# A change to a kernel

A Trainium2 kernel in raw Bass. Each change is traced through the code before it is run; then its result is given, and at the end why.

## The inputs

From the reference program:

~~~python
D_MODEL = 1024
BATCH = 1
SEQ = 1024
DEPTH = 1
N_META = 16
HGRN_HEAD_V = 128
HGRN_WIDTH = D_MODEL // 2
HGRN_HEADS = HGRN_WIDTH // HGRN_HEAD_V
HGRN_EXPAND = 128
HGRN_KDIM = HGRN_HEADS * HGRN_EXPAND
CHUNK = 64
POOL_WINDOWS = (2, 4, 8, 16)
POOL_GROUPS = len(POOL_WINDOWS)
POOL_WIDTH = D_MODEL // 2
POOL_GROUP_DIM = POOL_WIDTH // POOL_GROUPS
D_FF = 2816
CONV_WIDTH = 3
EPS = 1e-6
LOG_FLOOR = 1e-30
SPLITS = (HGRN_KDIM, HGRN_KDIM, HGRN_WIDTH, HGRN_WIDTH, POOL_WIDTH, D_MODEL, D_MODEL)
IN_COLS = sum(SPLITS)
ATT_HEADS = 8
ATT_KV_HEADS = 2
ATT_HEAD_DIM = 64
ATT_GROUP = ATT_HEADS // ATT_KV_HEADS
WINDOW = 128
BLOCK = 128
ML_HEADS = 4
ML_HEAD_DIM = 128
ML_CHUNK = 64
CONV_WIDTH_2 = 4
MEM_LEN = 256
X_HEADS = 4
X_HEAD_DIM = 128
N_GROUPS = 4
EXPERTS_PER_GROUP = 8
N_EXPERTS = N_GROUPS * EXPERTS_PER_GROUP
TOP_K = 2
D_EXPERT = 512
MOE_BLOCK = 128
ATT_Q = ATT_HEADS * ATT_HEAD_DIM
ATT_KV = ATT_KV_HEADS * ATT_HEAD_DIM
ML_W = ML_HEADS * ML_HEAD_DIM
def setup_inputs(seed=0):
    out = dict(first_inputs(seed))
    for name, value in second_inputs(seed + 1).items():
        if name != "x":
            out[name + "_2"] = value
    return out
def setup_inputs(seed=0):
    import zlib
    import numpy as np
    out = dict(_drawn_inputs(seed))
    spreads = {}
    factors = {'ffn_conv_b': 3.187,
     'conv_b_2': 7.349,
     'att_sinks_2': 3.051,
     'norm_att_out_2': 5.505,
     'norm_ml_out_2': 5.01,
     'norm_cross_2': 8.0,
     'norm_mem_2': 8.0,
     'norm_ffn_2': 4.099,
     'b_router_group_2': 5.819,
     'b_router_expert_2': 6.589,
     'norm_final_2': 2.815}
    for name, (base, spread) in spreads.items():
        noise = np.random.default_rng([zlib.crc32(name.encode()), seed]).standard_normal(out[name].shape)
        drawn = base * np.exp(spread * noise) if base else spread * noise
        out[name] = __import__('jax').numpy.asarray(drawn.astype(out[name].dtype))
    for name, factor in factors.items():
        out[name] = (out[name] * factor).astype(out[name].dtype)
    return out
~~~

## The kernel

This version passes the check below. Parts that the changes do not touch are left out, as marked.

~~~python
from contextlib import ExitStack
import concourse.bass as bass
from concourse import mybir
F32 = mybir.dt.float32
F32R = mybir.dt.float32r
I32 = mybir.dt.int32
U32 = mybir.dt.uint32
ALU = mybir.AluOpType
ACT = mybir.ActivationFunctionType
AX = mybir.AxisListType
ds = bass.ds
P = 128
D = 1024
KD = D // P
SEQ = 1024
META = 16
HEAD = P - META
WIDE = SEQ + P
CHUNKS = WIDE // P
# ... lines 20 to 39 left out
QH, DH = 8, 64
WIN = 128
# ... lines 42 to 50 left out
ROUTER = NG + NE
# ... lines 52 to 57 left out
def buffer(ctx, nc, name, shape, dt=F32, side="left"):
    return ctx.enter_context(nc.sbuf_tensor(name, shape, dt, side=side))
# ... lines 60 to 122 left out
def stage_load(nc, ctx, A, K, bank, h0, u, h0_dram, v_d, raw, w_in, early):
# ... lines 124 to 135 left out
    with ExitStack() as inner:
# ... lines 137 to 164 left out
        def _(sp):
# ... lines 166 to 169 left out
            def store(g):
                sp.wait_ge(low_kept, 2 * g + 3)
                sp.wait_ge(high_kept, 2 * g + 3)
                cols = slice(META + 2 * g * P if g else 0, META + (2 * g + 2) * P)
# ... lines 174 to 182 left out
            sp.dma_start(gain[:, :], A["mix_norm_pre"].to_broadcast([P, D])).then_inc(gain_in, 16)
# ... lines 184 to 189 left out
            for name, source, n in VECS:
                a = A[source]
                c = VEC[name]
                if name == "norm_att":
                    for e in range(2):
                        sp.dma_start(rows[c % P:c % P + n, c // P, e * DH:(e + 1) * DH],
                                     a[:, e * n * DH:(e + 1) * n * DH].rearrange("o (j d) -> (o j) d", d=DH)).then_inc(rows_in, 16)
# ... lines 197 to 257 left out
        def _(pe):
# ... lines 259 to 275 left out
            def values(c):
                at = 0 if c == 0 else META + (c - 1) * P
                part = slice(at, at + size(c))
# ... lines 279 to 523 left out
def stage_recur(nc, ctx, A, K, bank, u, q_d, k_d, lf_d, v_d, o, sig_d, pool_d, raw, wh, wl, pool_rows, proj):
    (lf0, lf1, qk0, qk1, v0, v1, summed, subbed, exped, scaled, scored, picked, turned, kd_kept, added, state_made, o_mm, o_kept,
     cleared) = sems(
        ctx, nc, "h", "lf0 lf1 qk0 qk1 v0 v1 summed subbed exped scaled scored picked turned kd_kept added state_made o_mm o_kept cleared")
# ... lines 528 to 538 left out
    with ExitStack() as inner:
# ... lines 540 to 563 left out
        def head(h):
            return slice(h * P, (h + 1) * P)
        @block.sync
        def _(sp):
# ... lines 568 to 575 left out
            def chunk(c):
                if c >= 2:
                    sp.wait_ge(o_mm, c - 1)
                sp.dma_start(kc[:, c % 2, :], k_d[c].rearrange("p h t -> p (h t)")).then_inc(qk_in[c % 2], 16)
                sp.dma_start(qc[:, c % 2, :], q_d[c].rearrange("p h t -> p (h t)")).then_inc(qk_in[c % 2], 16)
                sp.dma_start(vc[:, c % 2, :], v_d[c]).then_inc(v_in[c % 2], 16)
# ... lines 582 to 590 left out
            chunk(0)
            decays(1)
            chunk(1)
            weights(2)
            weights(3)
            for i in range(SLOTS):
# ... lines 597 to 599 left out
                if l == 0 and c and c + 1 < CHUNKS:
                    chunk(c + 1)
# ... lines 602 to 617 left out
        def _(pe):
# ... lines 619 to 627 left out
            def group(i):
# ... lines 629 to 639 left out
                m.then_inc(scored, 1)
# ... lines 641 to 670 left out
        def _(dve):
# ... lines 672 to 683 left out
            def differences(c, first, end):
# ... lines 685 to 689 left out
                for l in range(first, min(end, LEVELS)):
                    left, right = halves(b[:, :], l)
                    x_left, x_right = halves(x[:, s, l, :], l)
                    middle = left[:, :, (1 << l) - 1:1 << l].to_broadcast(list(left.shape))
                    dve.tensor_tensor(x_left, middle, left, ALU.subtract)
                    dve.tensor_tensor(x_right, right, middle, ALU.subtract)
                if end > LEVELS:
                    last = heads(b[:, :])[:, :, P - 1:P].to_broadcast([P, HALF, P])
# ... lines 698 to 711 left out
            def pick(i):
                c, l = divmod(i, GROUPS)
                dve.wait_ge(scored, i + 1)
                if i:
                    dve.wait_ge(picked, i)
                mask = level[:, l:l + 1, :].to_broadcast([P, HALF, P])
# ... lines 718 to 1108 left out
def stage_ffn(nc, ctx, A, K, bank, y, acc, h, h_store, u, inner_, raw, w_in, wh, wl, down_raw, down_in):
# ... lines 1110 to 1118 left out
    after = [vec[:, VEC["ffn_pre"] + k:VEC["ffn_pre"] + k + 1] for k in range(KD)]
    uh, ul = u
    with ExitStack() as inner:
# ... lines 1122 to 1151 left out
        def _(pe):
# ... lines 1153 to 1163 left out
            def first(e, splits, at, shift, k, done):
                for j, (c, w) in enumerate(splits):
                    out, cols = bank[at + j][:, 0:w], slice(shift + c, shift + c + w)
# ... lines 1167 to 1280 left out
def stage_down(nc, ctx, A, K, bank, hidden, y, acc, h, h_load, raw, w_in, wh, wl):
# ... lines 1282 to 1285 left out
    with ExitStack() as inner:
# ... lines 1287 to 1301 left out
        def _(pe):
            pe.sem_inc(used, 2)
            def step(half, k, s, first=False, last=False):
                pe.wait_ge(lo_made, ready(KF * half + k))
                for j in range(KD):
                    if first and half:
                        pe.wait_ge(kept, j + 1)
                    col = slice(j * P, (j + 1) * P)
# ... lines 1310 to 1386 left out
            act.preload_act_table_set(LN_EXP)
        @block.gpsimd
        def _(pool):
            for half in range(2):
                part = acc[:, half * BANK:(half + 1) * BANK]
                for j in range(KD):
                    n = KD * half + j
                    if n == 2 * KD - 1:
                        continue
                    pool.wait_ge(squared, n + 1)
                    if j == 0:
                        pool.tensor_copy(part, sqs[:, n % 4, :]).then_inc(added, 1)
                    else:
                        pool.wait_ge(added, n)
                        pool.tensor_tensor(part, part, sqs[:, n % 4, :], ALU.add).then_inc(added, 1)
AHEAD = 3
CT = 8
QTILE, KTILE, TILES2 = 8, 12, 13
GROUPS2 = (((640, 128), (2560, 264)), ((1792, 384),), ((2176, 384),))
WIDTHS2 = tuple(sum(n for _, n in g) for g in GROUPS2)
def stage_in2(nc, ctx, A, K, bank, y, h, h_store, u, qa, ka, va, qk, vm, og, cols, dist, sinks, rows_d):
    (gin0, gin1, w0, w1, misc, g_hi, g_lo, g_used, gmm, sig_made, g_kept, hi_made, lo_made, mm, taken, conv, conv_used, cleared,
     gates_made, rturned, act_rows, rows, aturned, cols_made, rows_out, made, logs, rstd_made, scaled, h_made, sq_made, sq_used, u_hi, u_lo, logs2,
     rstd2, turned2, rcol_made, stored) = sems(
        ctx, nc, "i", "gin0 gin1 w0 w1 misc g_hi g_lo g_used gmm sig_made g_kept hi_made lo_made mm taken conv conv_used cleared "
        "gates_made rturned act_rows rows aturned cols_made rows_out made logs rstd_made scaled h_made sq_made sq_used u_hi u_lo logs2 "
        "rstd2 turned2 rcol_made stored")
    g_in, w_in = (gin0, gin1), (w0, w1)
    ident, vec, reset, ones, eps = K["ident"], K["vec"], K["reset"], K["ones"], K["eps"]
    gain = [vec[:, VEC["ffn_post"] + k:VEC["ffn_post"] + k + 1] for k in range(KD)]
    into = [vec[:, VEC["norm_mix2"] + k:VEC["norm_mix2"] + k + 1] for k in range(KD)]
    EARLY = 6
    w = A["w_in_2"][0].rearrange("(k p) n -> p k n", p=P)
    cw, cb = VEC["conv_w2"], VEC["conv_b2"]
    LOADS = (16, 16, 32, 32, 48, 48, 64, 64, 96, 96, 128, 128, 144)
    HALF_IN = (32, 48, 64)
    uh, ul = u
    with ExitStack() as inner:
        raw = buffer(inner, nc, "i_raw", [P, KD * WIDTHS2[0]])
        wh = buffer(inner, nc, "i_w_hi", [P, KD * WIDTHS2[0]], F32R)
# ... lines 1427 to 1432 stand in the diff
        v_rows, q_rows = vm[0:ML_H, 0:4 * SEQ], qa[0:ML_H, :, :].rearrange("p k t -> p (k t)")
        gi, lf, m_, negm = (v_rows[:, j * SEQ:(j + 1) * SEQ] for j in range(4))
        b, a = (q_rows[:, j * SEQ:(j + 1) * SEQ] for j in range(2))
        row2 = q_rows[:, 2 * SEQ:4 * SEQ].rearrange("p (c r t) -> p c r t", r=2, t=P)
        v_heads = vm[:, :].rearrange("p (c h t) -> p c h t", c=NB, h=ML_H)
        rstd, token = va[:, 1:, :].rearrange("p c t -> p (c t)"), ka[:, P:P + SEQ]
        sq = [og[:, 2 * j:2 * j + 2, :].rearrange("p c t -> p (c t)") for j in range(2)]
        def wide_bank(i):
            return bank[4 + i % 2] if i >= NB else bank[(2 + i) % NB]
        def tile_bank(n, j):
            return bank[2 * ((n + 1) % 2) + j]
        def group(t, n):
            return t[:, 0:KD * WIDTHS2[n]].rearrange("p (k n) -> p k n", k=KD)
        def slot(t, n):
            return t[:, n % 2 * D:(n % 2 + 1) * D].rearrange("p (k n) -> p k n", k=KD)
        @block.sync
        def _(sp):
            def load_group(n):
                for h in range(2):
                    half, at = slice(4 * h, 4 * h + 4), 0
                    for c, size in GROUPS2[n]:
                        sp.dma_start(group(raw, n)[:, half, at:at + size], w[:, half, c:c + size]).then_inc(g_in[h], 16)
# ... lines 1455 to 1461 stand in the diff
            sp.wait_ge(g_lo, KD)
            for n in range(TILES2):
                if n >= 2:
                    sp.wait_ge(lo_made, n - 1)
                to = slot(raw, n)
                if n < QTILE:
                    sp.dma_start(to, w[:, :, 768 + n * P:768 + (n + 1) * P]).then_inc(w_in[n % 2], 16)
                elif n < KTILE:
                    for e in range(2):
                        c = (n - QTILE + 4 * e) * DH
                        sp.dma_start(to[:, :, e * DH:(e + 1) * DH], w[:, :, c:c + DH]).then_inc(w_in[n % 2], 16)
                else:
                    sp.dma_start(to, w[:, :, 4 * P:5 * P]).then_inc(w_in[n % 2], 16)
                if n == QTILE:
                    sp.wait_ge(rows, 12)
                    sp.dma_start(rows_d.rearrange("c r h t -> h c r t"), row2).then_inc(rows_out, 16)
            sp.wait_ge(lo_made, TILES2)
            load_group(1)
            sp.wait_ge(g_lo, 2 * KD)
            load_group(2)
            sp.wait_ge(rows_out, 16)
        @block.gpsimd
        def _(pool):
            pool.iota(dist[:, 1, :], [[-1, 2 * WIN]], base=WIN, channel_multiplier=1, allow_small_or_imprecise_dtypes=True).then_inc(made, 1)
            pool.wait_ge(made, 1)
            d = dist[:, 1, :]
            pool.affine_select(d, d, [[-1, 2 * WIN]], ALU.is_ge, -NEG, base=WIN, channel_multiplier=1).then_inc(made, 1)
            pool.wait_ge(made, 2)
            pool.affine_select(d, d, [[1, 2 * WIN]], ALU.is_gt, -NEG, base=0, channel_multiplier=-1).then_inc(made, 1)
            pool.wait_ge(made, 3)
            pool.affine_select(dist[:, 0, :], d, [[1, 2 * WIN]], ALU.is_ge, -NEG, base=-WIN, channel_multiplier=0)
        @block.tensor
        def _(pe):
            def wide(n, first=0):
                h, l = group(wh, n), group(wl, n)
                for c in range(first, NB):
                    i = NB * n + c
                    if NB <= i < NB + 2:
                        pe.wait_ge(sig_made, NB)
                    elif NB + 2 <= i < 2 * NB + 2:
# ... lines 1502 to 1629 left out
        def _(dve):
# ... lines 1631 to 1651 left out
            def take(n):
# ... lines 1653 to 1656 left out
                for j, (c, size) in enumerate(SEQS):
# ... lines 1658 to 1660 left out
                    elif n < KTILE:
                        x = dve.scalar_tensor_tensor(qa[:, n - QTILE, c:c + size], out, DH ** -0.5, factor, ALU.mult, ALU.mult)
                    else:
                        x = dve.tensor_tensor(ka[:, P + c:P + c + size], out, factor, ALU.mult)
# ... lines 1665 to 1675 left out
                    m.then_inc(conv if j < 3 else conv_used, 1)
            def rows_first():
                dve.wait_ge(rturned, 1)
                for j in range(2):
                    then(dve.tensor_copy(gi[:, j * BANK:(j + 1) * BANK], bank[4 + j][0:ML_H, :]))
                dve.wait_ge(act_rows, 4)
                for j in range(2):
                    half = slice(j * BANK, (j + 1) * BANK)
                    then(dve.scalar_tensor_tensor(lf[:, half], bank[6 + j][0:ML_H, :], 0.0, lf[:, half], ALU.min, ALU.subtract))
            def rows_second():
                then(dve.tensor_tensor_scan(m_, lf, gi, 0.0, ALU.add, ALU.max))
                for j in range(2):
                    half = slice(j * BANK, (j + 1) * BANK)
                    then(dve.tensor_tensor_scan(b[:, half], reset[0:ML_H, :], lf[:, half], 0.0, ALU.mult, ALU.add))
                then(dve.tensor_tensor(a, gi, b, ALU.subtract))
            def rows_third():
                b3, m3 = (x.rearrange("p (c t) -> p c t", t=P) for x in (b, m_))
                then(dve.tensor_tensor(row2[:, :, 0, :], b3, m3, ALU.subtract))
                then(dve.tensor_copy(row2[:, 0, 1, :], row2[:, 0, 0, :]))
                then(dve.tensor_tensor(row2[:, 1:, 1, :], row2[:, 1:, 0, :], m3[:, 0:NB - 1, P - 1:P].to_broadcast([ML_H, NB - 1, P]), ALU.add))
                then(dve.tensor_scalar(negm, m_, -1.0, None, ALU.mult))
            dve.memset(g[:, 0:AHEAD], 0.0).then_inc(cleared, 1)
            dve.memset(ka[:, 0:P], 0.0)
            dve.memset(va[:, 0, :], 0.0)
            dve.wait_ge(cleared, 1)
            dve.wait_ge(rstd_made, len(SEQS))
            scale(0)
            add(0)
            low_group(0, 0)
            for k in range(1, KD):
                scale(k)
                if k == 1:
                    low_stream(0)
                add(k)
                low_group(0, k)
                if k > 1:
                    low_stream(k - 1)
            low_stream(KD - 1)
            dve.wait_ge(turned2, 1)
            dve.tensor_copy(rcol[:, :], wide_bank(0)[:, BANK - NB:BANK]).then_inc(rcol_made, 1)
# ... lines 1716 to 1721 stand in the diff
            low(1)
            for n in range(QTILE):
                convolve(n)
                low(n + 2)
                if n == 0:
                    rows_first()
                elif n == 1:
                    rows_second()
                elif n == 2:
                    rows_third()
            dve.wait_ge(aturned, 1)
            dve.tensor_copy(cols[:, 0, :, :], bank[6][:, 0:NB * ML_H].rearrange("p (c h) -> p c h", h=ML_H)).then_inc(cols_made, 1)
            for n in range(QTILE, TILES2 - 2):
                take(n)
                low(n + 2)
            for n in range(TILES2 - 2, TILES2):
                take(n)
            for k in range(KD):
                low_group(1, k)
            for c in range(NB):
                dve.wait_ge(gmm, NB + c + 1)
                dve.tensor_scalar(v_heads[:, c, 0:3, 0:P], bank[4 + c % 2][:, 0:384].rearrange("p (h t) -> p h t", t=P), rcol[:, c:c + 1], None, ALU.mult).then_inc(g_kept, 1)
                if c == NB - 2:
                    for k in range(KD - 2):
                        low_group(2, k)
            for k in range(KD - 2, KD):
                low_group(2, k)
def stage_mixers(nc, ctx, A, K, bank, qa, ka, va, qk, vm, og, cols, dist, sinks, rows_d, mk, mv, mem_rows, w_in):
    (scored, logit, maxed, exped, root, turned, pt_kept, pvmm, small, spread, inverse_kept, scaled, sq_made, sums, logs, rstd_made, placed, v_wide) = sems(
        ctx, nc, "a", "scored logit maxed exped root turned pt_kept pvmm small spread inverse_kept scaled sq_made sums logs rstd_made placed v_wide")
    (bc0, bc1, rm_made, dec, gate_made, fmm, s_made, q_made, kt, kw_made, omm, den_made, hmade, umm, state,
     v_ones, hs_made, h2_made, hback, hb_kept, wexp) = sems(
        ctx, nc, "m", "bc0 bc1 rm_made dec gate_made fmm s_made q_made kt kw_made omm den_made hmade umm state v_ones "
        "hs_made h2_made hback hb_kept wexp")
    (mem_in, wk_in, wv0, wv1, mem_ss, mem_normed, mem_turned, mem_kept, kv_mm, kv_kept) = sems(
        ctx, nc, "e", "mem_in wk_in wv0 wv1 mem_ss mem_normed mem_turned mem_kept kv_mm kv_kept")
    bc_in = (bc0, bc1)
    w_kv = A["w_ckv_2"][0].rearrange("(k p) n -> p k n", p=P)
    MB = MEM // P
    ident, ones, vec, eps, causal = (K[n] for n in ("ident", "ones", "vec", "eps", "causal"))
    KEYS = 2 * WIN
    SC = P ** -0.5
    S, T = bank[0:2], bank[2:4]
    M, O, N, F = bank[4], bank[5], bank[6], bank[7]
    U = M
    LAST = NB - 1
    with ExitStack() as inner:
        lg = buffer(inner, nc, "logits", [P, 2, QH, KEYS])
        pt = buffer(inner, nc, "probs_t", [P, 2, QH, P])
        mx = buffer(inner, nc, "row_max", [P, 2, 3, QH])
        den = buffer(inner, nc, "row_den", [P, 2, 2, QH])
        vz = buffer(inner, nc, "values_wide", [P, CHUNKS, 2, P])
        att = buffer(inner, nc, "att_cols", [P, 2, QH * DH])
        inverse_row = buffer(inner, nc, "att_inverse", [P, QH * DH])
        att_sq = buffer(inner, nc, "att_squares", [P, QH * DH])
        att_r = buffer(inner, nc, "att_rstd", [P, P])
        bc = buffer(inner, nc, "m_rows", [P, 2, 2, BANK])
        sc = buffer(inner, nc, "m_s", [P, BANK])
        qw = buffer(inner, nc, "m_qw", [P, BANK])
        kw = buffer(inner, nc, "m_kw", [P, BANK])
        ws = buffer(inner, nc, "m_ws", [P, 2, ML_H])
        st = buffer(inner, nc, "m_c", [P, ML_H * VW])
        hr = buffer(inner, nc, "m_h", [P, BANK])
        h2 = buffer(inner, nc, "m_h_normed", [P, BANK])
        hd = buffer(inner, nc, "m_den", [P, 2, ML_H])
        hs = buffer(inner, nc, "m_ss", [P, 3, ML_H])
        mem_sums = buffer(inner, nc, "e_ss", [P, MB, 3])
        mt = buffer(inner, nc, "e_mem", [P, KD, MEM])
        wk = buffer(inner, nc, "e_wk", [P, KD, BANK])
        block = inner.enter_context(nc.Block())
        def heads(ap):
            return ap.rearrange("p (h t) -> p h t", t=P)
        def head(h):
            return slice(h * P, (h + 1) * P)
        def wide(h):
            return slice(h * VW, h * VW + P + 1)
        def result(h):
            return (O, N)[h // 2][:, h % 2 * VW:h % 2 * VW + P + 1]
        def change(h):
            return U[:, h * VW:h * VW + P + 1] if h < ML_H - 1 else N[:, 2 * VW:2 * VW + P + 1]
        def with_sum(c, h):
# ... lines 1803 to 1808 stand in the diff
                if c == 2:
                    sp.dma_start(mem_rows[:, :, :], A["mem_2"][0].rearrange("(b p) d -> p b d", p=P)).then_inc(mem_in, 16)
                    sp.dma_start(wk[:, :, :], w_kv[:, :, 0:BANK]).then_inc(wk_in, 16)
                if c == 4:
                    sp.wait_ge(kv_mm, 2)
                    sp.dma_start(wk[:, :, 0:MEM], w_kv[:, :, BANK:BANK + MEM]).then_inc(wv0, 16)
                if c == 6:
                    sp.wait_ge(kv_mm, 4)
                    sp.dma_start(wk[:, :, MEM:BANK], w_kv[:, :, BANK + MEM:2 * BANK]).then_inc(wv1, 16)
                    for n in range(2):
                        load_out2(sp, A, mem_rows[:, n, :], w_in[n], n + 4)
                if c >= 2:
                    sp.wait_ge(state, c)
                sp.dma_start(bc[:, c % 2, :, :], rows_d[c:c + 1, :, :, :].rearrange("a r h t -> a r (h t)").to_broadcast([P, 2, BANK])).then_inc(bc_in[c % 2], 16)
        @block.gpsimd
        def _(pool):
            ones_column = vm[:, :].rearrange("p (c h t) -> p c h t", c=NB, h=ML_H)[:, :, :, P:P + 1]
            pool.memset(ones_column, 1.0).then_inc(v_ones, 1)
            pool.memset(vz[:, :, :, :], 0.0).then_inc(v_wide, 1)
            pool.wait_ge(v_wide, 1)
            for kv in range(2):
                half = slice(kv * DH, (kv + 1) * DH)
                pool.tensor_copy(vz[:, :, kv, half], va[:, :, half]).then_inc(v_wide, 1)
        @block.tensor
        def _(pe):
            def scores(n, groups):
                for g in groups:
                    if g == 0 and n >= 2:
                        pe.wait_ge(inverse_kept, n - 1)
# ... lines 1838 to 1846 stand in the diff
                    pe.wait_ge(state, c + 1)
                for h in range(ML_H):
                    m = pe.matmul(M[:, head(h)], qk[:, 4 + h, chunk(c)], qk[:, h, chunk(c)], start=True, stop=True)
                m.then_inc(fmm, 1)
            def keys(c):
                if c:
                    pe.wait_ge(pt_kept, 4 * c)
                for h in range(ML_H):
                    m = pe.transpose(T[0][:, head(h)], qk[:, 4 + h, chunk(c)], ident[:, :])
                m.then_inc(kt, 1)
            def read(c):
                pe.wait_ge(s_made, c + 1)
                pe.wait_ge(q_made, c + 1)
                pe.wait_ge(state, c + 1)
                if c == 0:
                    pe.wait_ge(v_ones, 1)
                else:
                    pe.wait_ge(hmade, c)
                for h in range(ML_H):
                    pe.matmul(result(h), sc[:, head(h)], with_sum(c, h), start=True, stop=False)
                    m = pe.matmul(result(h), qw[:, head(h)], st[:, wide(h)], start=False, stop=True)
                m.then_inc(omm, 1)
            def memory_turn(j):
                pe.wait_ge(mem_normed, MB)
                if j:
                    pe.wait_ge(mem_kept, 2 * j)
                for r in range(2):
                    for b in range(MB):
                        m = pe.transpose(F[:, r * MEM + b * P:r * MEM + (b + 1) * P], mem_rows[:, b, (2 * j + r) * P:(2 * j + r + 1) * P], ident[:, :])
                m.then_inc(mem_turned, 1)
            def memory_project(j):
                pe.wait_ge(mem_kept, KD)
                pe.wait_ge(wk_in if j < 4 else (wv0, wv1)[(j - 4) // 2], 16)
                if j:
                    pe.wait_ge(kv_kept, j)
                if j >= 1:
                    pe.wait_ge(logs, j)
                for t in range(KD):
                    if j < 4:
                        m = pe.matmul(F[:, 0:MEM], wk[:, t, head(j)], mt[:, t, :], start=t == 0, stop=t == KD - 1)
                    else:
                        b, c = j % 2, (j - 4) // 2 * MEM
                        m = pe.matmul(F[:, 0:MEM], mt[:, t, b * P:(b + 1) * P], wk[:, t, c:c + MEM], start=t == 0, stop=t == KD - 1)
                m.then_inc(kv_mm, 1)
            def write(c):
                pe.wait_ge(kw_made, c + 1)
                for h in range(ML_H):
                    if h == ML_H - 1:
                        pe.wait_ge(hmade, c + 1)
                    m = pe.matmul(change(h), kw[:, head(h)], with_sum(c, h), start=True, stop=True)
                m.then_inc(umm, 1)
            def turn(n):
                for g in range(4):
                    if g == 0 and n:
                        pe.wait_ge(scaled, n)
                    if g == 1:
                        if n:
                            pe.wait_ge(hb_kept, n)
                        else:
                            pe.wait_ge(kw_made, 1)
                    if g >= 2:
                        pe.wait_ge(pt_kept, 4 * n + g - 1)
                    pe.wait_ge(exped, 8 * n + 2 * g + 2)
                    for r in range(4):
                        m = pe.transpose(T[1 - g % 2][:, r * P:(r + 1) * P], lg[:, n % 2, 2 * g + r // 2, (r % 2) * P:(r % 2 + 1) * P], ident[:, :])
                    m.then_inc(turned, 1)
            def weigh(n):
                if n == 0:
                    pe.wait_ge(v_wide, 3)
# ... lines 1916 to 1930 stand in the diff
                pe.wait_ge(sq_made, n + 1)
                pe.wait_ge(kv_kept, n + 1)
                for j in range(4):
                    m = pe.matmul(F[:, MEM:MEM + P], ones[:, :], att_sq[:, head(j)], start=j == 0, stop=j == 3)
                m.then_inc(sums, 1)
            def h_back(c):
                pe.wait_ge(h2_made, c + 1)
                if c < LAST:
                    pe.wait_ge(kw_made, c + 2)
                else:
                    pe.wait_ge(pt_kept, 4 * NB)
                for h in range(ML_H):
                    m = pe.transpose(T[0][:, head(h)], h2[:, head(h)], ident[:, :])
                m.then_inc(hback, 1)
            scores(0, range(4))
            decays(0)
            keys(0)
            for i in range(NB):
                if i:
                    h_back(i - 1)
                if i < LAST:
                    scores(i + 1, (0, 1))
                read(i)
                if i == 0:
                    memory_turn(0)
                    memory_turn(1)
                else:
                    memory_project(i - 1)
                write(i)
                if i < LAST:
                    scores(i + 1, (2, 3))
                if i == 0:
                    memory_turn(2)
                if i:
                    att_sums(i - 1)
                turn(i)
                if i < LAST:
                    keys(i + 1)
                weigh(i)
                spread_inverse(i)
                if i == 0:
                    memory_turn(3)
                if i < LAST:
                    decays(i + 1)
                else:
                    memory_project(i)
            h_back(LAST)
            att_sums(LAST)
        @block.vector
        def _(dve):
            def logits(n, groups):
                d = dist[:, 0 if n == 0 else 1, :]
                for g in groups:
                    dve.wait_ge(scored, 4 * n + g + 1)
# ... lines 1985 to 1992 stand in the diff
                dve.wait_ge(logit, 4 * n + 2 * f + 2)
                dve.tensor_reduce(mx[:, s, 0, part], lg[:, s, part, :], AX.X, ALU.max).then_inc(maxed, 1)
                dve.wait_ge(maxed, made + 1)
                dve.tensor_tensor(mx[:, s, 0, part], mx[:, s, 0, part], sinks[:, part], ALU.max).then_inc(maxed, 1)
                dve.wait_ge(maxed, made + 2)
                dve.tensor_scalar(mx[:, s, 1, part], mx[:, s, 0, part], -1.0, None, ALU.mult)
                dve.tensor_tensor(mx[:, s, 2, part], sinks[:, part], mx[:, s, 0, part], ALU.subtract).then_inc(maxed, 1)
            def front(c):
                s = c % 2
                dve.wait_ge(bc_in[s], 16 * (c // 2) + 16)
                r0 = heads(bc[:, s, 0, :])
                dve.tensor_tensor(ws[:, s, :], cols[:, 0, c, :], r0[:, :, P - 1], ALU.add).then_inc(rm_made, 1)
                dve.wait_ge(rm_made, 2 * c + 1)
                dve.tensor_tensor(r0, r0, causal[:, :].unsqueeze(1).to_broadcast([P, ML_H, P]), ALU.add).then_inc(rm_made, 1)
            def queries(c):
                dve.wait_ge(gate_made, c + 1)
                if c:
                    dve.wait_ge(omm, c)
                dve.scalar_tensor_tensor(heads(qw[:, :]), qk[:, 0:4, chunk(c)], SC, heads(bc[:, c % 2, 1, :]), ALU.mult, ALU.mult).then_inc(q_made, 1)
            def weights(c):
                dve.wait_ge(dec, c + 1)
                dve.wait_ge(fmm, c + 1)
                if c:
                    dve.wait_ge(omm, c)
                dve.scalar_tensor_tensor(sc[:, :], bc[:, c % 2, 0, :], SC, M[:, :], ALU.mult, ALU.mult).then_inc(s_made, 1)
            def memory_keep(j):
                dve.wait_ge(mem_turned, j + 1)
                for r in range(2):
                    k = 2 * j + r
                    dve.tensor_scalar(mt[:, k, :], F[:, r * MEM:(r + 1) * MEM], vec[:, VEC["norm_mem"] + k:VEC["norm_mem"] + k + 1], None, ALU.mult).then_inc(mem_kept, 1)
            def memory_store(j):
                dve.wait_ge(kv_mm, j + 1)
                if j < 4:
                    dve.tensor_copy(mk[:, j, :], F[:, 0:MEM]).then_inc(kv_kept, 1)
                else:
                    b, c = j % 2, (j - 4) // 2 * MEM
                    dve.tensor_copy(mv[:, b, c:c + MEM], F[:, 0:MEM]).then_inc(kv_kept, 1)
            def hidden(c):
                dve.wait_ge(omm, c + 1)
                for e in range(2):
                    part = slice(2 * e, 2 * e + 2)
                    total = (O, N)[e][:, 0:2 * VW].rearrange("p (h t) -> p h t", t=VW)[:, :, P]
                    dve.scalar_tensor_tensor(hd[:, 0, part], total, -1.0, cols[:, 1, c, part], ALU.mult, ALU.max).then_inc(den_made, 1)
                for e in range(2):
                    part = slice(2 * e, 2 * e + 2)
# ... lines 2038 to 2054 left out
            def keep(n):
                for g in range(4):
# ... lines 2057 to 2059 left out
                    dve.tensor_copy(pt[:, :, 2 * g:2 * g + 2, :].rearrange("p r h t -> p h r t"), T[1 - g % 2][:, :].rearrange("p (h r t) -> p h r t", h=2, r=2)).then_inc(pt_kept, 1)
            def finish(n):
# ... lines 2062 to 2064 left out
                dve.tensor_tensor(den[:, s, 0, :], den[:, s, 0, :], mx[:, s, 2, :], ALU.add).then_inc(small, 1)
                dve.wait_ge(small, 2 * n + 1)
                dve.reciprocal(den[:, s, 1, :], den[:, s, 0, :]).then_inc(small, 1)
                dve.wait_ge(small, 2 * n + 2)
            def scale(n):
                dve.wait_ge(pvmm, n + 1)
                dve.wait_ge(inverse_kept, n + 1)
                if n >= 2:
                    dve.wait_ge(placed, n - 1)
                dve.tensor_tensor(att[:, n % 2, :], inverse_row[:, :], T[1][:, :], ALU.mult).then_inc(scaled, 1)
            def place(n):
                dve.wait_ge(rstd_made, n + 1)
                dve.tensor_tensor(qa[:, :, chunk(n)], heads(att[:, n % 2, :]), att_r[:, :].unsqueeze(1).to_broadcast([P, 4, P]), ALU.mult).then_inc(placed, 1)
# ... lines 2078 to 2116 left out
        def _(act):
# ... lines 2118 to 2126 left out
            def exponentials(n, f):
                s = n % 2
                act.wait_ge(maxed, 6 * n + 3 * f + 3)
                for h in range(4 * f, 4 * f + 4):
                    act.activation(lg[:, s, h, :], lg[:, s, h, :], ACT.Exp, bias=mx[:, s, 1, h:h + 1], accum_out=den[:, s, 0, h:h + 1]).then_inc(exped, 1)
                if f:
                    act.activation(mx[:, s, 2, :], mx[:, s, 2, :], ACT.Exp).then_inc(root, 1)
            def keep_inverse(n):
# ... lines 2135 to 2137 left out
                act.copy(inverse_row[:, :], S[0][:, :]).then_inc(inverse_kept, 1)
# ... lines 2139 to 2141 left out
            def att_root(n):
# ... lines 2143 to 2145 left out
                act.activation(att_r[:, :], F[:, MEM:MEM + P], ACT.Ln, bias=eps[:, 0:1], scale=1.0 / (QH * DH)).then_inc(logs, 1)
# ... lines 2147 to 2163 left out
            def keys(c):
                act.wait_ge(kt, c + 1)
                act.wait_ge(wexp, c + 1)
                for h in range(ML_H):
                    x = act.mul(kw[:, head(h)], T[0][:, head(h)], ws[:, c % 2, h:h + 1])
                x.then_inc(kw_made, 1)
            def h_out(c):
                act.wait_ge(hback, c + 1)
                for h in range(ML_H):
                    x = act.mul(qk[:, h, chunk(c)], T[0][:, head(h)], vec[:, VEC["norm_ml"] + h:VEC["norm_ml"] + h + 1])
# ... lines 2174 to 2206 left out
XH = 4
OUT2_LOADS = 48
def load_out2(sp, A, raw, w_in, n):
    source = A["w_out_2"][0][:, n * P:(n + 1) * P]
    to = raw.rearrange("p (k n) -> p k n", k=KD)
    for e in range(2):
        half = source[e * 4 * DH:(e + 1) * 4 * DH, :].rearrange("(j d) n -> d j n", d=DH)
        sp.dma_start(to[e * DH:(e + 1) * DH, 0:4, :], half).then_inc(w_in, 16)
    sp.dma_start(to[:, 4:KD, :], source[8 * DH:, :].rearrange("(k p) n -> p k n", p=P)).then_inc(w_in, 16)
def stage_out2(nc, ctx, A, K, bank, qa, h, h_load, uh, ul, acc, raw, wh, wl, w_in):
# ... lines 2217 to 2221 left out
    after = [vec[:, VEC["norm_cross"] + k:VEC["norm_cross"] + k + 1] for k in range(KD)]
# ... lines 2223 to 2228 left out
    def x(n):
        e, k = divmod(n, KD)
        return (qa[:, k, :] if k < 4 else h[:, k - 4, :])[:, e * BANK:(e + 1) * BANK]
# ... lines 2232 to 2358 left out
def stage_cross(nc, ctx, A, K, bank, h, uh, ul, acc, mk, mv, raw, first_hi, first_lo, w_in, wr, br, router_gain):
    (hi_made, lo_made, qmm, q_kept, summed, logs, rstd_made, scales_made, scored, maxed, negmax, exped, inverted, probs, turned,
     pt_kept, omm, co_hi, co_lo, wmm, h_made, router_in) = sems(
        ctx, nc, "x", "hi_made lo_made qmm q_kept summed logs rstd_made scales_made scored maxed negmax exped inverted probs turned "
# ... lines 2363 to 2369 left out
    with ExitStack() as inner:
# ... lines 2371 to 2375 left out
        pt = buffer(inner, nc, "x_probs_t", [P, 2 * XH, P])
        mx = buffer(inner, nc, "x_max", [P, 2, XH])
        den = buffer(inner, nc, "x_den", [P, 2, 2, XH])
# ... lines 2379 to 2387 left out
        def _(sp):
# ... lines 2389 to 2398 left out
            sp.dma_start(br[:, 0:NG], A["b_router_group_2"].to_broadcast([P, NG])).then_inc(router_in, 16)
            sp.dma_start(br[:, NG:ROUTER], A["b_router_expert_2"].to_broadcast([P, NE])).then_inc(router_in, 16)
            sp.dma_start(router_gain[:, :], A["norm_ffn_2"].to_broadcast([P, D])).then_inc(router_in, 16)
# ... lines 2402 to 2407 left out
        def _(pe):
# ... lines 2409 to 2416 left out
            def scores(n):
                pe.wait_ge(q_kept, 4 if n < 4 else 8)
                if n >= 2:
                    pe.wait_ge(exped, 4 * n - 4)
                for j in range(XH):
                    m = pe.matmul(bank[n % 2 * 2 + j // 2][:, (j % 2) * MEM:(j % 2 + 1) * MEM], q[:, j, n * P:(n + 1) * P], mk[:, j, :], start=True, stop=True)
                m.then_inc(scored, 1)
            def turn(n):
                pe.wait_ge(probs, n + 1)
# ... lines 2426 to 2431 left out
            def attend(n):
# ... lines 2433 to 2435 left out
                for j in range(XH):
                    for r in range(2):
                        m = pe.matmul(bank[6][:, j * P:(j + 1) * P], mv[:, r, j * P:(j + 1) * P], pt[:, 2 * j + r, :], start=r == 0, stop=r == 1)
# ... lines 2439 to 2462 left out
            scores(0)
            query(1, 0)
            pe.wait_ge(logs, 1)
            scores(1)
            for n in range(3):
# ... lines 2468 to 2470 left out
                scores(n + 2)
            turn(3)
            attend(3)
            scores(5)
            project(0, 0)
            for n in range(4, 7):
# ... lines 2477 to 2479 left out
                if n < 6:
                    scores(n + 2)
# ... lines 2482 to 2490 left out
        def _(dve):
            def maxima(n):
                s = n % 2
                dve.wait_ge(scored, n + 1)
# ... lines 2495 to 2499 left out
            def normalize(n):
                s = n % 2
                dve.wait_ge(exped, 4 * n + 4)
                dve.reciprocal(den[:, s, 1, :], den[:, s, 0, :]).then_inc(inverted, 1)
                dve.wait_ge(inverted, n + 1)
                dve.tensor_tensor(pr[:, s, :, :], pr[:, s, :, :], den[:, s, 1, :].unsqueeze(2).to_broadcast([P, XH, MEM]), ALU.mult).then_inc(probs, 1)
            def keep_turned(n):
                if n:
                    dve.wait_ge(omm, n)
                for g in range(2):
                    dve.wait_ge(turned, 2 * n + g + 1)
                    dve.tensor_copy(pt[:, 4 * g:4 * g + 4, :], bank[4 + g][:, :].rearrange("p (h t) -> p h t", h=4)).then_inc(pt_kept, 1)
# ... lines 2512 to 2547 left out
        def _(act):
# ... lines 2549 to 2556 left out
            def exponentials(n):
# ... lines 2558 to 2561 left out
                for j in range(XH):
                    act.activation(pr[:, s, j, :], bank[2 * s + j // 2][:, (j % 2) * MEM:(j % 2 + 1) * MEM], ACT.Exp, scale=rstd[:, 2, n:n + 1],
                                   bias=mx[:, s, j:j + 1], accum_out=den[:, s, 0, j:j + 1]).then_inc(exped, 1)
# ... lines 2565 to 2600 left out
def stage_route(nc, ctx, A, K, bank, h, gates, assigned, token, table, xn_d, wr, br, gain, raw, pieces_in):
# ... lines 2602 to 2606 left out
    with ExitStack() as inner:
# ... lines 2608 to 2611 left out
        lg = buffer(inner, nc, "r_logits", [P, NB, ROUTER])
# ... lines 2613 to 2617 left out
        both = buffer(inner, nc, "r_both", [P, NB + 1, NE])
        before = buffer(inner, nc, "r_before", [P, NB, NE])
# ... lines 2620 to 2709 left out
        def _(dve):
# ... lines 2711 to 2716 left out
            def over(ap, m):
                return ap.unsqueeze(2).to_broadcast([P, NB, m])
            def along(ap, m):
                return ap.unsqueeze(1).to_broadcast([P, NB, m])
# ... lines 2721 to 2733 left out
            then(dve.tensor_tensor(lg[:, :, :], bank[4][:, 0:NB * ROUTER].rearrange("p (b n) -> p b n", n=ROUTER), over(ss[:, 2, :], ROUTER), ALU.mult))
            then(dve.tensor_tensor(lg[:, :, :], lg[:, :, :], along(br[:, :], ROUTER), ALU.add))
            dve.wait_ge(iotas, 4)
            then(dve.tensor_reduce(sm[:, 0, :], lg[:, :, 0:NG], AX.X, ALU.max))
            dve.tensor_tensor(g4b[:, :, :], lg[:, :, 0:NG], over(sm[:, 0, :], NG), ALU.subtract).then_inc(act_rows, 1)
            then(dve.tensor_tensor(g4[:, :, :], lg[:, :, 0:NG], over(sm[:, 0, :], NG), ALU.is_equal))
# ... lines 2740 to 2744 left out
            for g in range(NG):
                then(dve.tensor_tensor(em[:, :, g * EPG:(g + 1) * EPG], lg[:, :, NG + g * EPG:NG + (g + 1) * EPG],
                                       g4[:, :, g:g + 1].to_broadcast([P, NB, EPG]), ALU.add))
# ... lines 2748 to 2793 left out
            def marks(ap, m, steps):
                return ap.unsqueeze(2).to_broadcast([P, ap.shape[1], m]), steps.unsqueeze(1).to_broadcast([P, ap.shape[1], m])
            then(dve.tensor_tensor(in_block[:, :, :], *marks(begin[:, :], MAXB, begins[:, :]), ALU.is_equal))
            then(dve.tensor_tensor(in_block[:, :, :], in_block[:, :, :], own[:, :].unsqueeze(2).to_broadcast([P, 2 * NB, MAXB]), ALU.mult))
# ... lines 2798 to 2801 left out
            then(dve.tensor_tensor(big[0:1, 0:extra, :], iota[0:1, 0:extra].unsqueeze(2).to_broadcast([1, extra, NE]), ex[0:1, 2, :].unsqueeze(1).to_broadcast([1, extra, NE]), ALU.is_ge))
# ... lines 2803 to 2814 left out
def stage_experts(nc, ctx, A, K, bank, assigned, token, table, xn_d, y_d, raw, pieces_in, h, gates, out):
# ... lines 2816 to 2823 left out
    with ExitStack() as inner:
# ... lines 2825 to 2849 left out
        def _(sp):
# ... lines 2851 to 2856 left out
            sp.dma_start(gain[:, :], A["norm_final_2"].rearrange("(a d) -> a d", a=1).to_broadcast([P, D])).then_inc(gain_in, 16)
# ... lines 2858 to 2927 left out
        def _(pe):
# ... lines 2929 to 2934 left out
            def three(out, hi, lo, q, c, first, last):
                col = slice(c, c + BANK)
# ... lines 2937 to 3062 left out
        def _(dve):
# ... lines 3064 to 3067 left out
            def rows_low(b):
                for h in range(2):
                    dve.wait_ge(x_hi, 2 * b + h + 1)
                    half = slice(KE * h, KE * h + KE)
# ... lines 3072 to 3127 left out
def program(nc, A, out):
# ... lines 3129 to 3138 left out
    with ExitStack() as ctx:
        K = constants(ctx, nc)
        buffer(ctx, nc, "edge", [P, 2 * LINE - 8], side="right")
        bank = [ctx.enter_context(nc.psum_tensor(f"bank{j}", [P, BANK], F32)) for j in range(8)]
        before = nc.snapshot_sems()
# ... lines 3144 to 3169 left out
        with ExitStack() as ffn:
# ... lines 3171 to 3192 left out
            qa = buffer(att, nc, "qa", [P, 4, SEQ], side="right")
            vm = buffer(mixers, nc, "vm", [P, NB * ML_H * VW], side="right")
            ka = buffer(mixers, nc, "ka", [P, WIDE], side="right")
            y = [qa[:, k, :] for k in range(4)] + [vm[:, k * SEQ:(k + 1) * SEQ] for k in range(4)]
            wh, wl = (b[:, :, :, :].rearrange("p s k n -> p s (k n)") for b in (wh, wl))
            stage_down(nc, ctx, A, K, bank, hidden, y, ka[:, P:P + SEQ], h, h1_d[:, :, TAPS - 1:], down_raw, down_in, wh, wl)
        end_part(nc, before)
        memory, router = ExitStack(), ExitStack()
        with mixers:
# ... lines 3202 to 3204 left out
            sinks = buffer(mixers, nc, "sinks", [P, QH], side="right")
            va = buffer(mixers, nc, "va", [P, CHUNKS, P], side="right")
            with ExitStack() as pair:
                u_pair = [tiles_of(buffer(pair, nc, n, [P, KD, SEQ], F32R)) for n in ("u_mix_hi", "u_mix_lo")]
                stage_in2(nc, ctx, A, K, bank, y, h, h2_d, u_pair, qa, ka, va, h, vm, og, cols, dist, sinks, rows_d)
# ... lines 3210 to 3213 left out
            stage_mixers(nc, ctx, A, K, bank, qa, ka, va, h, vm, og, cols, dist, sinks, rows_d, mk, mv, raw, w_in)
        with memory:
# ... lines 3216 to 3218 left out
            with att:
                stage_out2(nc, ctx, A, K, bank, qa, h, h2_d, uh, ul, acc, raw, wh, wl, w_in)
# ... lines 3221 to 3230 left out
_INS = ["x", "meta_tokens", "mix_norm_pre", "mix_norm_post", "w_in", "hgrn_lower_bounds", "hgrn_out_norm", "w_branch_hgrn",
        "pool_proj", "pool_scale", "w_branch_pool", "w_out", "ffn_norm_pre", "ffn_norm_post", "ffn_w_gate", "ffn_w_up",
        "ffn_conv_w", "ffn_conv_b", "ffn_w_down", "mem_2", "norm_mix_2", "w_in_2", "b_gates_2", "conv_w_2", "conv_b_2",
        "att_sinks_2", "norm_att_out_2", "norm_ml_out_2", "w_out_2", "norm_cross_2", "norm_mem_2", "w_cq_2", "w_ckv_2",
# ... lines 3235 to 3251 left out
~~~

## The check

Each version is built for the chip and then run in the instruction-level simulator with its race detector on. The run must end, and the outputs must be finite and agree with the reference within bounds. A version can fail by a data race, a semaphore race, a deadlock, NaN or inf, wrong values, a read of memory that it has not written, or a refusal by the build. The simulator fills memory that was never written with NaN and refuses most reads of bytes that still belong to an earlier tile.

## Change 1, to the kernel above

~~~diff
--- before.py
+++ after.py
@@ -1427,6 +1427,7 @@
         wl = buffer(inner, nc, "i_w_lo", [P, KD * WIDTHS2[0]], F32R)
         g = buffer(inner, nc, "i_conv_in", [P, AHEAD + SEQ])
         gb = buffer(inner, nc, "i_gate_bias", [P, 2 * ML_H])
+        loaded_sinks = buffer(inner, nc, "i_sinks", [P, QH])
         gt = buffer(inner, nc, "i_gates", [P, NB, 2 * ML_H])
         rcol = buffer(inner, nc, "i_rstd_cols", [P, NB])
         block = inner.enter_context(nc.Block())
@@ -1455,7 +1456,7 @@
                         at += size
             load_group(0)
             sp.dma_start(gb[:, :], A["b_gates_2"].to_broadcast([P, 2 * ML_H])).then_inc(misc, 16)
-            sp.dma_start(sinks[:, :], A["att_sinks_2"].to_broadcast([P, QH])).then_inc(misc, 16)
+            sp.dma_start(loaded_sinks[:, :], A["att_sinks_2"].to_broadcast([P, QH])).then_inc(misc, 16)
             for k in range(0, KD, 2):
                 sp.wait_ge(h_made, k + 2)
                 sp.dma_start(h_store[:, k:k + 2, :], h[:, k:k + 2, :]).then_inc(stored, 16)
@@ -1716,6 +1717,7 @@
             dve.wait_ge(h_made, KD)
             dve.wait_ge(stored, 16 * (KD // 2))
             dve.wait_ge(misc, 32)
+            dve.tensor_copy(sinks[:, :].rearrange("p (g r) -> p g r", r=2), loaded_sinks[:, :].rearrange("p (r g) -> p g r", r=2))
             dve.wait_ge(sig_made, NB)
             dve.tensor_tensor(gt[:, :, :], gt[:, :, :], gb[:, :].unsqueeze(1).to_broadcast([P, NB, 2 * ML_H]), ALU.add).then_inc(gates_made, 1)
             low(0)
@@ -1803,6 +1805,8 @@
             return vm[:, (c * ML_H + h) * VW:(c * ML_H + h) * VW + P + 1]
         def chunk(c):
             return slice(c * P, (c + 1) * P)
+        def score(g, r):
+            return S[r][:, g % 2 * KEYS:(g % 2 + 1) * KEYS]
         @block.sync
         def _(sp):
             for c in range(NB):
@@ -1838,9 +1842,8 @@
                     if 4 * n + g >= 2:
                         pe.wait_ge(logit, 4 * n + g - 1)
                     for r in range(2):
-                        h = 2 * g + r
-                        part = slice(h // 4 * DH, (h // 4 + 1) * DH)
-                        m = pe.matmul(S[g % 2][:, r * KEYS:(r + 1) * KEYS], qa[part, h % 4, chunk(n)], ka[part, n * P:n * P + KEYS], start=True, stop=True)
+                        part = slice(r * DH, (r + 1) * DH)
+                        m = pe.matmul(score(g, r), qa[part, g, chunk(n)], ka[part, n * P:n * P + KEYS], start=True, stop=True)
                     m.then_inc(scored, 1)
             def decays(c):
                 if c:
@@ -1916,15 +1919,16 @@
                 pe.wait_ge(pt_kept, 4 * n + 4)
                 for kv in range(2):
                     for r in range(2):
-                        m = pe.matmul(T[1][:, :], vz[:, n + r, kv, :], pt[:, r, kv * 4:kv * 4 + 4, :], start=kv == r == 0, stop=kv == r == 1)
+                        probs = pt[:, r, :, :].rearrange("p (g e) t -> p e g t", e=2)[:, kv]
+                        m = pe.matmul(T[1][:, :], vz[:, n + r, kv, :], probs, start=kv == r == 0, stop=kv == r == 1)
                 m.then_inc(pvmm, 1)
             def spread_inverse(n):
                 pe.wait_ge(small, 2 * n + 2)
                 if n < LAST:
-                    pe.wait_ge(logit, 4 * n + 7)
+                    pe.wait_ge(logit, 4 * n + 8)
                 for j in range(4):
                     for e in range(2):
-                        inverse = den[:, n % 2, 1, 4 * e + j:4 * e + j + 1].to_broadcast([P, DH])
+                        inverse = den[:, n % 2, 1, 2 * j + e:2 * j + e + 1].to_broadcast([P, DH])
                         m = pe.matmul(S[0][e * DH:(e + 1) * DH, head(j)], inverse, ident[:, :], start=True, stop=True)
                 m.then_inc(spread, 1)
             def att_sums(n):
@@ -1985,8 +1989,8 @@
                     if n >= 2 and g == 0:
                         dve.wait_ge(turned, 4 * n - 4)
                     for r in range(2):
-                        h = 2 * g + r
-                        m = dve.scalar_tensor_tensor(lg[:, n % 2, h, :], d, -(2.0 ** (-8.0 * (h + 1) / QH)), S[g % 2][:, r * KEYS:(r + 1) * KEYS], ALU.mult, ALU.add)
+                        h = g + 4 * r
+                        m = dve.scalar_tensor_tensor(lg[:, n % 2, 2 * g + r, :], d, -(2.0 ** (-8.0 * (h + 1) / QH)), score(g, r), ALU.mult, ALU.add)
                     m.then_inc(logit, 1)
             def maxima(n, f):
                 s, part, made = n % 2, slice(4 * f, 4 * f + 4), 3 * (2 * n + f)
~~~

### Trace

**Step 1. The hunks in order.**
- `loaded_sinks` adds an SBUF buffer [P, 8] F32, 32 bytes per partition, in the stage_in2 inner stack.
- The sinks DMA now writes `loaded_sinks`; `misc` is unchanged.
- A DVE `tensor_copy` after `dve.wait_ge(misc, 32)` permutes `loaded_sinks` into `sinks`.
- `score(g, r)` is `S[r][:, g % 2 * KEYS:...]`: the bank follows r and the half bank follows g.
- `scores` uses partitions r*64 onward, `qa[part, g]`, and output `score(g, r)`. Its wait on `logit` is kept.
- `weigh` takes pt slots by `(g e)`, index kv.
- `spread_inverse` waits `logit` 4n+8 instead of 4n+7 and reads den slot 2j+e.
- `logits` puts head g+4r into lg slot 2g+r and reads `score(g, r)`.

**Step 2. Are the sinks written before they are read, and in the right order?** The two `misc` increments of 16 come from the gb load and the sinks load. Thus `misc` >= 32 means both have fully landed, and the copy follows on DVE. The destination view "p (g r) -> p g r" with r=2 has shape [P, 4, 2]. The source view "p (r g) -> p g r" with r=2 has the same shape. So sinks[2g+r] = loaded[4r+g]. For g=1, r=1, slot 3 receives head 5. Both operands are F32 in SBUF, and at most three dims are used. The next instruction on DVE touches gt and gb, not sinks. The readers of `sinks` are in stage_mixers, after this stage's block. The copy carries no increment of its own, but stage_in2 has hundreds of later DVE instructions, each with semaphores. Nothing here fails.

**Step 3. Is the slot-to-head map the same everywhere?** `scores` for g=0 computes head 0 from partitions 0:64 and head 4 from 64:128, both from `qa[part, 0]`. The old code read head h at part h//4, column h%4, so head g+4r gives part r, column g: equal. The keys half is part r, equal too. The slope uses h = g+4r and is stored at lg slot 2g+r. For g=3, r=1 the head is 7 and the slot is 7.

`maxima(n, f)` waits for `logit` 4n+2f+2. With f=0 that covers groups 0 and 1, slots 0 to 3, which is `part`. The sinks in those slots are permuted alike. `exponentials` works slot by slot, and `turn` takes slot 2g + r//2, so pt keeps the slots.

**Step 4. Are the probabilities and inverses picked correctly?** In `weigh`, `pt[:, r, :, :]` is [P, 8, 128]. The view "p (g e) t -> p e g t" indexed by kv is [P, 4, 128], holding slots 2g+kv, which are heads g+4kv. It has 512 columns in one bank, and its partition dim stays first. Output column block g with the value half kv is the old layout. `spread_inverse` puts slot 2j+e, head j+4e, at partitions e*64 and columns head(j), as before. Wrong values are not found in this map.

**Step 5. Do the two row tiles share a bank?** Within one group, r=0 uses array rows 0 to 63 and writes S[0]; r=1 uses rows 64 to 127 and writes S[1]. The Trainium skill's PSUM page says different row tiles must not write one bank at the same time. Here each bank always receives scores from one row tile. The pair is clean for TensorE against itself.

**Step 6. Can PE write a bank that DVE is reading?** KEYS is 2*WIN = 256, so each 512-column bank holds two halves, and every group now writes both S[0] and S[1]. The only `logit` wait in `scores` is:
`if 4 * n + g >= 2: pe.wait_ge(logit, 4 * n + g - 1)`.

- n=0, g=0: no wait. It writes columns 0:256 of S[0] and S[1]; `scored` becomes 1.
- n=0, g=1: no wait. It writes columns 256:512 of S[0] and S[1].
- DVE logits(0), g=0: `dve.wait_ge(scored, 4 * n + g + 1)` is `scored` >= 1. It then reads columns 0:256 of S[0] and S[1].

The g=1 matmuls and the g=0 reads have no edge between them. The outputs use all 128 partitions, so bank and quadrant both coincide.

A middle trip, n=0, g=2: PE waits `logit` >= 1, so only group 0 has been read. Group 1's read, columns 256:512 of both banks, may be running while PE writes columns 0:256 of both. For n=3, g=0 the wait is `logit` >= 11, which by itself leaves out group index 11 (n=2, g=3). `inverse_kept` >= 2 concerns ACT's read of S[0]; `spread_inverse(1)` has already had PE wait for `logit` >= 12, which covers that DVE read. The last trip, n=7, g=3, waits for 30, leaving index 30 (g=2) unread at that point.

The bytes are disjoint, so element data is safe. The bank is not: the Trainium skill's PSUM page says that a TensorE write and a VectorE read in one bank and quadrant at once raise `PSUM_COLLISION`, disjoint columns included, and that guarding goes by bank. Before the change, consecutive groups alternated `S[g % 2]`, and `logit` >= 4n+g-1 released exactly that bank.

**Step 7. Does another edge close it?** `scores(0, range(4))` is the first PE call of the stage, so no other PE wait stands between g=0 and g=1. DVE's read of group 0 depends on `scored` 1 alone in the printed lines; line orders of DVE's main sequence are left out, but a delay of DVE would only move the overlap. Even then g=2 starts right after `logit` 1, when DVE goes on to group 1, whose scores are ready. Elsewhere the kernel guards disjoint columns of one bank: `memory_project` waits `logs` before writing F[:, 0:MEM] while ACT reads F[:, MEM:MEM+P]. `write` waits `hmade` before change(3) enters N. Bank sharing is thus treated as a conflict in this program.

**Step 8. Does the new spread wait hang?** `logit` 4n+8 is all four groups of n+1. PE issued `scores(n + 1, (2, 3))` before `turn(n)`, so their inputs precede the wait on PE. Group 3 of logits needs `scored` 4n+8 and, at g=0 only, `turned` 4(n+1)-4 = 4n, which belongs to block n-1. The caller order on DVE is left out; no cycle shows. The raise correctly clears S[0] of the last group's read, now that group 3 uses S[0] too.

**Step 9. Weighing.** The head permutation, the sinks copy and the spread wait hold. The `scores` wait still assumes alternating banks, and the conflict is met at the first two groups on practically every schedule. The forecast is a PSUM bank conflict between PE's matmul into `score(1, r)` and DVE's read of `score(0, r)`. The residual doubt is whether the detector counts disjoint halves of a bank.

Verdict before the run: it fails with a data race (chance of passing: 12 in 100).

### Result

The version failed with a data race.

~~~text
PsumBankConflict: PSUM bank conflict (core 0): DVE READ(bank0) and the earlier PE WRITE(bank0) both use PSUM bank 0, partitions 0-31, and nothing orders them: the earlier instruction is PE instruction #9262 and engine DVE is only synchronized with PE instructions through #9261.
Prior Instruction I-10636 :  PE Matmult out=[dt.float32@bank0_set+256:[[512, 128], [1, 256]]] in=[dt.float32@ka_set:[[1152, 64], [1, 256]], dt.float32@qa_set+1024:[[4096, 64], [1, 128]]] start_tensor_calc=True stop_tensor_calc=True tile_size=(64, 128) tile_position=(0, 0) 
Current Instruction I-11484 : DVE TensorScalarPtr wait:S[a_scored]>=1 out=[dt.float32@logits_set:[[4096, 128], [1, 256]]] in=[dt.float32@dist_set:[[512, 128], [1, 256]], -0.5, dt.float32@bank0_set:[[512, 128], [1, 256]]] op0=AluOpType.mult reverse0=False op1=AluOpType.add reverse1=False apply_transpose=False is_tensor_scalar_addr=False is_scalar_tensor_tensor=True is_tensor_tensor_scan=False negate_second_output=False 
~~~

## Trying a fix

Step 6 found it: PE #9262 is group 1's matmul into bank0+256; DVE reads group 0 after `a_scored`>=1, synchronized only through #9261. Repair by pairs: DVE waits for both groups' writes, and PE refills both banks only after both reads, keeping `score(g, r)` and its row-tile separation.

~~~diff
--- before.py
+++ after.py
@@ -1840,6 +1840,6 @@
                     if g == 0 and n >= 2:
                         pe.wait_ge(inverse_kept, n - 1)
-                    if 4 * n + g >= 2:
-                        pe.wait_ge(logit, 4 * n + g - 1)
+                    if g % 2 == 0 and 4 * n + g:
+                        pe.wait_ge(logit, 4 * n + g)
                     for r in range(2):
                         part = slice(r * DH, (r + 1) * DH)
@@ -1986,5 +1986,5 @@
                 d = dist[:, 0 if n == 0 else 1, :]
                 for g in groups:
-                    dve.wait_ge(scored, 4 * n + g + 1)
+                    dve.wait_ge(scored, 4 * n + g // 2 * 2 + 2)
                     if n >= 2 and g == 0:
                         dve.wait_ge(turned, 4 * n - 4)
~~~

DVE now reads only after both groups of a pair are written, and PE writes the next pair only after all earlier reads. PE issues each pair contiguously, and its highest `logit` count per pair stays 4n or 4n+2, so the new waits should close no cycle. The left-out DVE order still matters for `spread_inverse` at 4n+8, and wrong values could have been hidden. Passing is likely. Chance of passing: 87 in 100.

The patched version passed the check.

The run confirms that pairing the waits removes the bank conflict and leaves no deadlock or wrong values in the checker; the patched version was not run on a chip. It cures the fault. It gives up every overlap of PE's score writes with DVE's score reads, which this bank layout does not allow, and keeps the row tiles in separate banks. The forecast rightly left DVE's call order open. No second place is seen, and no run tested either hunk alone.

## Why change 1 failed

The deciding rule is the Trainium skill's PSUM page: a TensorE write and a VectorE read in one bank and quadrant at once raise `PSUM_COLLISION`, disjoint columns included, and colliding reads mostly return wrong data. Before the change, `S[g % 2]` put consecutive groups in different banks, so `logit` >= 4n+g-1 released the bank about to be written. A chip would be harmed when the two overlap; not run there.

The trace in hindsight. The forecast was right. Step 6 decided it, and step 9 named the pair that the message prints. Step 6's other waits recount correctly: 1 for n=0, g=2; 11 for n=3, g=0; 30 for n=7, g=3. Its sentence "The bytes are disjoint, so element data is safe" is false for a chip, where a colliding read can return wrong data even at disjoint columns. Step 2's "hundreds of later DVE instructions, each with semaphores" rested on left-out lines. Step 8 rested on the left-out DVE call order; the patched version keeps the raised `logit` wait of 4n+8 and runs, which settles that doubt for the checker. The result also settles step 9's doubt: disjoint halves of a bank count as a conflict. The head permutation, examined in steps 2 to 4, stands unchanged in the patched version, which passed.

To carry over. When a change moves matmul outputs to other PSUM banks or halves, recompute for each producer and consumer wait which banks it releases; disjoint columns in one bank and quadrant still need an order between any two of PE, ACT and DVE.
